# A change to a kernel

A Trainium2 kernel in Tile. Each change is traced through the code before it is run; then its result is given, and at the end why.

## The inputs

From the reference program:

~~~python
D_MODEL = 1024
BATCH = 1
SEQ = 1024
DEPTH = 1
N_MEM = 256
ATTN_HEADS = 8
ATTN_HEAD_DIM = D_MODEL // 16
DILATED_PATTERNS = ((128, 1), (512, 4), (2048, 16))
RET_HEADS = 4
RET_QK_DIM = D_MODEL // 16
RET_V_DIM = D_MODEL // 8
RET_CHUNK = 128
RET_BASE_EXP = 5
ATTN_WIDTH = ATTN_HEADS * ATTN_HEAD_DIM
RET_QK_WIDTH = RET_HEADS * RET_QK_DIM
RET_V_WIDTH = RET_HEADS * RET_V_DIM
MIX_WIDTH = ATTN_WIDTH + RET_V_WIDTH
IN_PROJ_COLS = 3 * ATTN_WIDTH + 2 * RET_QK_WIDTH + 2 * RET_V_WIDTH
MEM_HEADS = 4
MEM_HEAD_DIM = D_MODEL // MEM_HEADS
N_GROUPS = 4
EXPERTS_PER_GROUP = 8
N_EXPERTS = N_GROUPS * EXPERTS_PER_GROUP
EXPERT_TOP_K = 2
EXPERT_FF = D_MODEL // 2
MOE_BLOCK = 128
NORM_EPS = 1e-6
GN_EPS = 1e-5
NEG_INF = -1e30
kernel_name = 'hybrid_dilated_retention_hmoe_encoder'
~~~

The reference program's inputs, by name, type and shape:

~~~text
x: float32 [1, 1024, 1024]
mem: float32 [1, 256, 1024]
norm_mix_w: float32 [1, 1024]
w_in: float32 [1, 1024, 3072]
attn_q_norm_w: float32 [1, 64]
attn_k_norm_w: float32 [1, 64]
ret_decay_f: float32 [1, 4]
ret_decay_b: float32 [1, 4]
ret_gn_w: float32 [1, 512]
w_out: float32 [1, 1024, 1024]
norm_mem_w: float32 [1, 1024]
norm_memkv_w: float32 [1, 1024]
w_mq: float32 [1, 1024, 1024]
w_mkv: float32 [1, 1024, 2048]
mem_q_norm_w: float32 [1, 256]
mem_k_norm_w: float32 [1, 256]
w_mo: float32 [1, 1024, 1024]
norm_moe_w: float32 [1, 1024]
w_group: float32 [1, 1024, 4]
w_router: float32 [1, 4, 1024, 8]
w_exp_gate: float32 [1, 32, 1024, 512]
w_exp_up: float32 [1, 32, 1024, 512]
w_exp_down: float32 [1, 32, 512, 1024]
~~~

## The kernel

This version passes the check below. Parts that the changes do not touch are left out, as marked.

~~~python
import math
from contextlib import ExitStack
import concourse.bass as bass
import concourse.tile as tile
from concourse import mybir
from concourse.bass import ds
from concourse.masks import make_identity
from concourse._compat import with_exitstack
F32 = mybir.dt.float32
F32R = mybir.dt.float32r
BF16 = mybir.dt.bfloat16
I32 = mybir.dt.int32
AF = mybir.ActivationFunctionType
OP = mybir.AluOpType
AX = mybir.AxisListType.X
PSUM = bass.MemoryType.PSUM
DRAM = bass.MemoryType.DRAM
P = 128
S = 1024
D = 1024
NT = S // P
KD = D // P
NMEM = 256
NEXP = 32
# ... lines 25 to 31 left out
PADJ = 16
# ... lines 33 to 60 left out
):
# ... lines 62 to 64 left out
        if dbg is not None and name in dbg:
            nc.sync.dma_start(dbg[name], ap)
    consts = ctx.enter_context(tc.tile_pool(name="consts", bufs=1, reuse_waits="tile"))
    cur = {}
    def sm():
        return cur["small"]
# ... lines 71 to 75 left out
    def bank(tag, bufs, name):
        return cur["psum"].tile([P, 512], F32, tag=tag, bufs=bufs, name=name)
# ... lines 78 to 87 left out
        act.activation(hi, src, AF.Identity, scale=scale)
        dve.scalar_tensor_tensor(lo, src, scale, hi.bitcast(F32), op0=OP.mult, op1=OP.subtract)
    def mm3(ps, ah, al, bh, bl, first, last, **kw):
        pe.matmul(ps, ah, bh, start=first, stop=False, **kw)
        pe.matmul(ps, al, bh, start=False, stop=False, **kw)
        pe.matmul(ps, ah, bl, start=False, stop=last, **kw)
# ... lines 94 to 113 left out
        def __init__(self, src, pool_, name, scale=None):
# ... lines 115 to 156 left out
    lg = consts.tile([P, 8], F32, name="lg")
    with ExitStack() as c1:
# ... lines 159 to 161 left out
        st = c1.enter_context(tc.tile_pool(name="p1st", bufs=2, reuse_waits="tile"))
        cx = c1.enter_context(ExitStack())
        sx = cx.enter_context(tc.tile_pool(name="p1x", bufs=2, side="right", reuse_waits="tile"))
        hTh = big.tile([P, KD, S], F32R, name="hTh")
        hTl = big.tile([P, KD, S], F32R, name="hTl")
        def load_x(u):
            xt = sx.tile([P, D], F32, tag="xt", bufs=3, name=f"xt{u}")
            nc.sync.dma_start(xt, x[u * P:(u + 1) * P, :])
            return xt
        def norm_a(u):
            xt = xts.pop(u) if u in xts else load_x(u)
# ... lines 173 to 175 left out
            rs = sm().tile([P, 1], F32, tag="rs", name=f"rs{u}")
            rsqrt(rs, ss, 1, 1.0 / D, NORM_EPS, "n1")
            xn = sx.tile([P, D], F32, tag="xn", name=f"xn{u}")
            dve.tensor_scalar(xn, xt, rs, None, op0=OP.mult)
            xts["n", u] = xn
        def norm_t(u):
            xn = xts.pop(("n", u))
# ... lines 183 to 188 left out
        def proj(ps, u, w):
            us = slice(u * P, (u + 1) * P)
# ... lines 191 to 208 left out
        Wkv.scale = col_weight(memkvw, KD, "kvw_t")
# ... lines 210 to 212 left out
        def unit_qk(c, u):
# ... lines 214 to 216 left out
            def chain():
# ... lines 218 to 221 left out
                rs = sm().tile([P, 8], F32, tag="rsq", name=f"rsq{c}_{u}")
# ... lines 223 to 225 left out
            def tail():
                pt = bank("tr", 3, f"tq{c}_{u}")
# ... lines 228 to 231 left out
                us = slice(u * P, u * P + P)
# ... lines 233 to 246 left out
        def unit_rqk(c, j):
# ... lines 248 to 269 left out
            def tail():
                if not isk:
                    return
                pt = bank("tr", 3, f"tkd{f}{half}")
# ... lines 274 to 333 left out
        def attn_consts():
            tmpA, tmpF, tmpK = [st.tile([P, 512], F32, tag="po", bufs=3, name=n)[:, 0:384] for n in ("tmpA", "tmpF", "tmpK")]
            tmpI, four = tmpF.bitcast(I32), tmpK.bitcast(I32)
            for r in range(4):
                pool.iota(tmpI[32 * r:32 * r + 32, :256].rearrange("p (k r x) -> p k r x", k=2, r=4),
                          pattern=[[128, 2], [1, 4], [4, 32]], base=-64 - r, channel_multiplier=-4)
# ... lines 340 to 371 left out
        def decay_tables():
# ... lines 373 to 376 left out
            pool.iota(iti.rearrange("p (k r x) -> p k r x", k=2, r=4), pattern=[[128, 2], [1, 4], [4, 32]], base=0,
                      channel_multiplier=0)
# ... lines 379 to 442 left out
    def load_head(hd, pl, pair):
# ... lines 444 to 452 left out
        for i in range(2):
            nc.sync.dma_start(H.kd[i].bitcast(F32), kd_s[i][:, hc].rearrange("(t p) c -> p t c", p=P))
            for r in range(4):
                base = rv_s[i][256 * r:256 * r + 32, hc]
# ... lines 457 to 465 left out
        H.kv, H.W, H.py, H.sq = [None] * 4, {}, {}, {}
# ... lines 467 to 473 left out
    with ExitStack() as c2:
# ... lines 475 to 512 left out
        def v_loads_A(hp):
            for i in range(2):
                for r in range(4):
                    base = v_s[i][r, 0:32, 192 * hp:192 * hp + 192]
                    src = bass.AP(tensor=base.tensor, offset=base.offset, ap=[[768, 32], [32 * 768, 9], [1, 192]])
                    nc.sync.dma_start(vA[i][32 * r:32 * r + 32].bitcast(F32), src)
        def v_loads_B(hp):
            for i in range(2):
                for r in range(4):
                    base = v_s[i][r, PADJ:PADJ + P, 192 * hp:192 * hp + 192]
# ... lines 523 to 650 left out
        def scale(pr, kind, b):
# ... lines 652 to 658 left out
        def finish(pr):
            hp, tA, tB = pr.hp, pr.o["tA"], pr.o["tB"]
            pool.tensor_tensor(tB.rearrange("p (r t y) -> p r t y", r=4, t=NT),
                               tA.rearrange("p (t r y) -> p r t y", r=4, t=NT),
                               tB.rearrange("p (r t y) -> p r t y", r=4, t=NT), OP.add)
# ... lines 664 to 670 left out
        at = {10: [lambda: Hs.append(load_head(0, r0, wraw_pair))]}
        def plan(n, f):
            at.setdefault(n, []).append(f)
        for hp in range(4):
# ... lines 675 to 687 left out
            for i, (kind, b) in enumerate((("A", 0), ("A", 1), ("B", 0), ("B", 1))):
                plan(n + 25 + i, lambda hp=hp, kind=kind, b=b: scale(pairs[hp], kind, b))
# ... lines 690 to 718 left out
    with ExitStack() as c3:
        open_psum(c3, "ps3")
        rc = c3.enter_context(tc.tile_pool(name="rcon", bufs=1, reuse_waits="tile"))
# ... lines 722 to 724 left out
        ones1 = rc.tile([P, 1], F32, name="ones1")
        dve.memset(ones1, 1.0)
        it = rc.tile([P, 2, 256], I32, name="it")
        dpos = rc.tile([P, 2, 256], F32, name="dpos")
        dneg = rc.tile([P, 2, 256], F32, name="dneg")
        for r in range(4):
            for ps_ in range(2):
                pool.iota(it[32 * r:32 * r + 32, ps_].rearrange("p (k r x) -> p k r x", k=2, r=4),
                          pattern=[[128, 2], [1, 4], [4, 32]], base=-128 * ps_ - r, channel_multiplier=-4)
# ... lines 734 to 736 left out
        g256 = rc.tile([P, 4], F32, name="g256")
        for f in range(2):
            rows = slice(64 * f, 64 * f + 64)
            act.activation(g256[rows], lg[rows, 4 * f:4 * f + 4], AF.Exp, scale=256.0)
        F_, B_ = slice(0, 64), slice(64, 128)
        def decay_of(H):
            dve.tensor_scalar(H.Dt, dpos, lg[:, H.hd:H.hd + 1], None, op0=OP.mult)
            dve.scalar_tensor_tensor(H.Dt, dneg, lg[:, 4 + H.hd:5 + H.hd], H.Dt, op0=OP.mult, op1=OP.add)
            act.activation(H.Dt, H.Dt, AF.Exp)
        def chunk_sum(H, c):
            ps = bank("tr", 2, f"kv{H.hd}{c}")
# ... lines 748 to 769 left out
        def ret_scores(H, c):
            hd = H.hd
            cc = slice(256 * c, 256 * c + 256)
            ps = bank("sc", 2, f"rs{hd}{c}")
            for par in range(2):
                kc = slice(256 * c + P * par, 256 * c + P * par + P)
                for j in range(2):
                    pe.matmul(ps[:, 256 * par:256 * par + 256], H.KS[:, kc], H.QQ[j][:, cc], start=j == 0, stop=j == 1)
# ... lines 778 to 782 left out
        def ret_low(H, c):
            w, wh = H.W[c]
            wl = rw.tile([P, 512], F32R, tag="wl", bufs=3, name=f"wl{H.hd}{c}")
            dve.tensor_tensor(wl, w, wh.bitcast(F32), OP.subtract)
            H.W[c] = wh, wl
        def ret_out(H, c):
            hd = H.hd
            hf, ci = divmod(c, 2)
            if ci == 0:
                H.py[hf] = bank("o", 3, f"py{hd}{hf}")
            if c == 0:
                H.yo = rw.tile([P, S], F32, tag="yo", name=f"yo_{hd}")
            cc = slice(256 * c, 256 * c + 256)
            (Sh, Sl), (wh, wl), v, qd = H.S[c], H.W.pop(c), H.v, H.qd
            dst = H.py[hf][:, 256 * ci:256 * ci + 256]
            ops = [(Sh, qd[0][:, cc]), (Sl, qd[0][:, cc]), (Sh, qd[1][:, cc])]
            for par in range(2):
                t = 2 * c + par
                pc = slice(256 * par, 256 * par + 256)
# ... lines 802 to 805 left out
        def ret_gate(H, hf):
# ... lines 807 to 809 left out
            hs = slice(512 * hf, 512 * hf + 512)
            dve.scalar_tensor_tensor(H.yo[:, hs], H.py[hf], gn[:, hd:hd + 1], H.gt[:, hs], op0=OP.mult, op1=OP.mult)
        def ret_var(H, hf):
            if hf == 0:
                H.pv = bank("va", 1, f"pv{H.hd}")
# ... lines 815 to 817 left out
        def ret_rstd(H):
            H.rs = sm().tile([P, NT], F32, tag="grs", name=f"grs{H.hd}")
            rsqrt(H.rs, H.pv[:, 0:NT], NT, 1.0 / P, GN_EPS, "gn")
        def ret_rows(H):
            ps = bank("tr", 2, f"grt{H.hd}")
            pe.transpose(ps[0:NT, 0:P], H.rs, ident)
            H.rT = sm().tile([NT, P], F32, tag="rT", name=f"grT{H.hd}")
            dve.tensor_copy(H.rT, ps[0:NT, 0:P])
        def ret_norm(H):
            hd = H.hd
            ro = rw.tile([P, S], F32, tag="ro", bufs=1, name=f"ro{hd}")
            rov = ro.rearrange("p (r t y) -> p t r y", t=NT, r=4)
            for hf in range(2):
                psR = bank("sc", 2, f"gR{hd}{hf}")
                for i in range(4):
                    c = 4 * hf + i
                    pe.matmul(psR[:, i * P:i * P + P], ident[0:NT, c:c + 1].to_broadcast([NT, P]), H.rT,
# ... lines 835 to 897 left out
    with ExitStack() as c4:
# ... lines 899 to 901 left out
        st = c4.enter_context(tc.tile_pool(name="p4st", bufs=3, reuse_waits="tile"))
        mixh = big.tile([P, KD, S], F32R, name="mixh")
        mixl = big.tile([P, KD, S], F32R, name="mixl")
        Wo.pool = whl
        for k in range(KD):
# ... lines 907 to 912 left out
        for s_ in range(16):
            c, u = divmod(s_, 8)
            us, ccol = slice(u * P, u * P + P), slice(512 * c, 512 * c + 512)
            xt = st.tile([P, 512], F32, tag="xr", name=f"xr{c}_{u}")
            nc.sync.dma_start(xt, x[us, ccol])
            ps = bank("mm", 4, f"po{c}_{u}")
            for k in range(KD):
                wh, wl = Wo.w[c][k]
                mm3(ps, mixh[:, k, us], mixl[:, k, us], wh, wl, k == 0, k == KD - 1)
# ... lines 922 to 925 left out
            dve.tensor_tensor(xt, ps, xt, OP.add)
            nc.sync.dma_start(x1_s[us, ccol], xt)
# ... lines 928 to 930 left out
    prob_s = scratch.tile([S, D], F32, name="prob_s")
    h3_s = scratch.tile([S, D], F32, name="h3_s")
    list_s = scratch.tile([NEXP * CAP, 2], F32, name="list_s")
    xlist_s = scratch.tile([NX * P, 2], F32, name="xlist_s")
    mp = ctx.enter_context(tc.tile_pool(name="moeper", bufs=1, reuse_waits="tile"))
    lists = mp.tile([P, NEXP, 2], F32, name="lists")
    idx = mp.tile([P, NEXP], I32, name="idx")
    masks = mp.tile([P, NT, 2, NEXP], F32, name="masks")
    ranks = mp.tile([P, NT, NEXP], F32, name="ranks")
    ents = mp.tile([P, NT, 2, 2], F32, name="ents")
# ... lines 941 to 944 left out
    with ExitStack() as c5:
        cv = c5.enter_context(ExitStack())
        ck = c5.enter_context(ExitStack())
        vper = cv.enter_context(tc.tile_pool(name="p5v", bufs=1, side="right", reuse_waits="tile"))
        kper = ck.enter_context(tc.tile_pool(name="p5k", bufs=1, side="right", reuse_waits="tile"))
        kT = [kper.tile([P, 8, NMEM], F32R, name=f"kT{i}") for i in range(2)]
        vT = [vper.tile([P, 8, NMEM], F32R, name=f"vT{i}") for i in range(2)]
        def row_norm(st, xt, xn, name):
            ss = sm().tile([P, 1], F32, tag="ss", name=name + "ss")
            act.activation(xn, xt, AF.Square, accum_out=ss)
            rs = sm().tile([P, 1], F32, tag="rs", name=name + "rs")
            rsqrt(rs, ss, 1, 1.0 / D, NORM_EPS, "n1")
            return rs
        def norm_rows(st, xt, name):
            xn = st.tile([P, D], F32, tag="xn", bufs=2, name=name + "xn")
            rs = row_norm(st, xt, xn, name)
            dve.tensor_scalar(xn, xt, rs, None, op0=OP.mult)
            return xn
        def rows_T(xn, name):
            res = []
            for kk in range(2):
                ps = bank("tr", 3, f"{name}tr{kk}")
                for k in range(4):
                    pe.transpose(ps[:, k * P:(k + 1) * P], xn[:, (4 * kk + k) * P:(4 * kk + k + 1) * P], ident)
                res.append(ps)
            return res
        def split_T(hi, lo, banks):
            for kk, ps in enumerate(banks):
                split(hi[:, 4 * kk:4 * kk + 4], lo[:, 4 * kk:4 * kk + 4], ps.rearrange("p (k t) -> p k t", k=4))
        def head_norm(st, ps, name):
            psv = ps.rearrange("p (h d) -> p h d", h=2)
            sq = st.tile([P, 512], F32, tag="sq", bufs=1, name=name + "sq")
            act.activation(sq, ps, AF.Square)
            ss = sm().tile([P, 2], F32, tag="ssm", name=name + "ss")
            dve.tensor_reduce(ss, sq.rearrange("p (h d) -> p h d", h=2), axis=AX, op=OP.add)
            rs = sm().tile([P, 2], F32, tag="rsm", name=name + "rs")
            rsqrt(rs, ss, 2, 1.0 / 256, NORM_EPS, "nm")
            kn = st.tile([P, 512], F32, tag="kn", bufs=2, name=name + "kn")
            dve.tensor_tensor(kn.rearrange("p (h d) -> p h d", h=2), psv, rs[:, :, None].to_broadcast([P, 2, 256]),
                              OP.mult)
            return kn
        def four_T(kn, name):
            pt = bank("tr", 3, name)
            for i in range(4):
                pe.transpose(pt[:, i * P:i * P + P], kn[:, i * P:i * P + P], ident)
            return pt
        with ExitStack() as c7:
            open_psum(c7, "ps7")
            wqp = c7.enter_context(tc.tile_pool(name="p7w", bufs=8, reuse_waits="tile"))
            mw_t = col_weight(memw, KD, "mw_t")
            Wq = Weights(w_mq, wqp, "wq", mw_t)
            with ExitStack() as c6:
                big = c6.enter_context(tc.tile_pool(name="p6big", bufs=1, reuse_waits="tile"))
                whl = c6.enter_context(tc.tile_pool(name="p6whl", bufs=4, reuse_waits="tile"))
                st = c6.enter_context(tc.tile_pool(name="p6st", bufs=2, reuse_waits="tile"))
# ... lines 1000 to 1003 left out
                memh = big.tile([P, KD, NMEM], F32R, name="memh")
                meml = big.tile([P, KD, NMEM], F32R, name="meml")
                xns = []
                for m in range(2):
                    xt = st.tile([P, D], F32, tag="xt", name=f"mt{m}")
                    nc.sync.dma_start(xt, mem[m * P:m * P + P, :])
                    xns.append(norm_rows(st, xt, f"mem{m}"))
                for i in range(2):
                    Wkv.split(0, i)
                for m in range(2):
                    ms = slice(m * P, m * P + P)
                    split_T(memh[:, :, ms], meml[:, :, ms], rows_T(xns[m], f"mem{m}"))
                for i in range(2, 4):
                    Wkv.split(0, i)
                def unit_key(c, m):
                    ms = slice(m * P, m * P + P)
                    ps = bank("mm", 3, f"mk{c}{m}")
                    kn = []
                    def main():
                        for k in range(KD):
                            wh, wl = Wkv.w[c][k]
                            mm3(ps, memh[:, k, ms], meml[:, k, ms], wh, wl, k == 0, k == KD - 1)
# ... lines 1026 to 1033 left out
                def unit_value(c, f2):
                    ps = bank("mm", 3, f"mv{c}{f2}")
                    def main():
                        for fi in range(2):
                            f = 2 * f2 + fi
                            fs = slice(f * P, f * P + P)
                            for k in range(KD):
                                wh, wl = Wkv.w[c][k]
                                mm3(ps[:, 256 * fi:256 * fi + 256], wh[:, fs], wl[:, fs], memh[:, k], meml[:, k],
                                    k == 0, k == KD - 1)
                    def chain():
                        f0 = 4 * (c - 2) + 2 * f2
# ... lines 1046 to 1066 left out
            st = c7.enter_context(tc.tile_pool(name="p7st", bufs=2, reuse_waits="tile"))
            Wm = Weights(w_mo, None, "wm")
            X, HH, QQ_, QP, SP_, PR, KN = {}, {}, {}, {}, {}, {}, {}
            def x1_load(u):
                X[u] = st.tile([P, D], F32, tag="xt", name=f"x1t{u}")
                nc.sync.dma_start(X[u], x1_s[u * P:u * P + P, :])
            def q_feat(u, banks):
                HH[u] = [st.tile([P, KD, P], F32R, tag=f"hh{i}", name=f"hh{i}_{u}") for i in range(2)]
                split_T(HH[u][0], HH[u][1], banks)
            def q_proj(u, c):
                ps = QP[u, c] = bank("mm", 3, f"mq{u}{c}")
                for k in range(KD):
                    wh, wl = Wq.w[c][k]
                    mm3(ps, HH[u][0][:, k], HH[u][1][:, k], wh, wl, k == 0, k == KD - 1)
            def q_norm(u, c):
                KN[u, c] = head_norm(st, QP.pop((u, c)), f"mq{u}{c}")
            def q_T(u, c):
                return four_T(KN.pop((u, c)), f"mqt{u}{c}")
            def q_split(u, c, pt):
                QQ_[u, c] = [st.tile([P, 4, P], F32R, tag=f"qT{i}", name=f"qT{i}_{u}{c}") for i in range(2)]
                split(QQ_[u, c][0], QQ_[u, c][1], pt.rearrange("p (f t) -> p f t", f=4))
            def m_scores(u, c):
                sp = SP_[u, c] = bank("sc", 2, f"ms{u}{c}")
                qh, ql = QQ_.pop((u, c))
# ... lines 1091 to 1095 left out
            def m_softmax(u, c):
                sp = SP_.pop((u, c))
                if c == 0:
                    PR[u] = st.tile([P, 4, NMEM], F32, tag="prob", name=f"prob{u}")
                prob = PR[u]
                mx = sm().tile([P, 2], F32, tag="mmx", name=f"mmx{u}{c}")
                dve.tensor_reduce(mx, sp.rearrange("p (h m) -> p h m", h=2), axis=AX, op=OP.max)
                dve.tensor_scalar(mx, mx, -1.0, None, op0=OP.mult)
                den = sm().tile([P, 2], F32, tag="mden", name=f"mden{u}{c}")
                for h in range(2):
                    act.activation(prob[:, 2 * c + h], sp[:, 256 * h:256 * h + 256], AF.Exp, bias=mx[:, h:h + 1],
                                   accum_out=den[:, h:h + 1])
                dve.reciprocal(den, den)
                dve.tensor_tensor(prob[:, 2 * c:2 * c + 2], prob[:, 2 * c:2 * c + 2],
                                  den[:, :, None].to_broadcast([P, 2, NMEM]), OP.mult)
                if c == 1:
                    nc.sync.dma_start(prob_s[u * P:u * P + P, :], PR.pop(u).rearrange("p h m -> p (h m)"))
            x1_load(0)
            x1_load(1)
            XN = {0: norm_rows(st, X.pop(0), "c0")}
            q_feat(0, rows_T(XN.pop(0), "c0"))
            XN[1] = norm_rows(st, X.pop(1), "c1")
            for u in range(NT + 1):
                if u < NT - 2:
                    x1_load(u + 2)
                tb = rows_T(XN.pop(u + 1), f"c{u + 1}") if u + 1 < NT else None
                if u < NT:
# ... lines 1123 to 1125 left out
                if tb:
                    q_feat(u + 1, tb)
                if u > 0:
                    m_scores(u - 1, 0)
                    pt = q_T(u - 1, 1)
                if u < NT:
                    q_proj(u, 1)
                if u > 0:
                    q_split(u - 1, 1, pt)
                if u < NT:
# ... lines 1136 to 1138 left out
                if u + 2 < NT:
                    XN[u + 2] = norm_rows(st, X.pop(u + 2), f"c{u + 2}")
                if u > 0:
                    m_scores(u - 1, 1)
                if u < NT:
# ... lines 1144 to 1169 left out
                nc.sync.dma_start(dst, src)
        raws = Raws()
        with ExitStack() as c8:
            open_psum(c8, "ps8")
            vwp = c8.enter_context(tc.tile_pool(name="p8vw", bufs=1, reuse_waits="tile"))
            VW = [vwp.tile([P, 8, D], F32R, name=f"VW{i}") for i in range(2)]
            rc = c8.enter_context(tc.tile_pool(name="p8con", bufs=1, reuse_waits="tile"))
            with ExitStack() as c9:
                Wm.pool = c9.enter_context(tc.tile_pool(name="p9whl", bufs=4, reuse_waits="tile"))
                moew_b = rc.tile([P, D], F32, name="moew_b")
                nc.sync.dma_start(moew_b, bass.AP(tensor=moew.tensor, offset=moew.offset, ap=[[0, P], [1, D]]))
                wr = rc.tile([P, KD, 36], F32, name="wr")
                nc.sync.dma_start(wr, w_route.rearrange("(k p) c -> p k c", p=P))
                moew_t = rc.tile([P, KD], F32, name="moew_t")
# ... lines 1184 to 1190 stand in the diff
                onesb = rc.tile([P, P], BF16, name="onesb")
                tl = rc.tile([P, 1], I32, name="tl")
# ... lines 1193 to 1200 stand in the diff
                dve.tensor_copy(tokp, ii[:, 0:NT])
                pool.iota(tl, pattern=[[0, 1]], base=S, channel_multiplier=1)
                dve.tensor_copy(lists[:, :, 0], tl.to_broadcast([P, NEXP]))
                dve.tensor_copy(xlast, tl)
                dve.memset(lists[:, :, 1], 0.0)
                nc.sync.dma_start(list_s.rearrange("(e s) c -> s e c", s=CAP), lists[0:CAP])
                macc = rc.tile([P, NEXP], BF16, name="macc")
                dve.memset(macc, 0.0)
                for c in range(2):
                    cc = slice(512 * c, 512 * c + 512)
                    for h in range(4):
                        if c == 0:
                            Wm.split(0, h)
                        for m in range(2):
                            ms = slice(m * P, m * P + P)
                            ps = bank("mm", 3, f"vw{c}{h}{m}")
                            for dk in range(2):
                                f = 2 * h + dk
                                wh, wl = Wm.w[c][f]
                                mm3(ps, vT[0][:, f, ms], vT[1][:, f, ms], wh, wl, dk == 0, dk == 1)
                            split(VW[0][:, 2 * h + m, cc], VW[1][:, 2 * h + m, cc], ps)
                        if c == 0:
                            Wm.split(1, h)
            cv.close()
            raws.pools[1] = ce.enter_context(tc.tile_pool(name="ew1", bufs=EW1, side="right", reuse_waits="tile")), "ew", EW1
            st = c8.enter_context(tc.tile_pool(name="p8st", bufs=2, reuse_waits="tile"))
            XR, PT, HB, LG, RT, RS = {}, {}, {}, {}, {}, {}
            def p_load(u):
                us = slice(u * P, u * P + P)
                XR[u] = st.tile([P, D], F32, tag="xt", bufs=3, name=f"x1b{u}")
                nc.sync.dma_start(XR[u], x1_s[us, :])
                PR[u] = st.tile([P, D], F32, tag="pr", name=f"prb{u}")
                nc.sync.dma_start(PR[u], prob_s[us, :])
            def p_split(u, banks):
                PT[u] = [st.tile([P, 8, P], F32R, tag=f"pT{i}", name=f"pT{i}_{u}") for i in range(2)]
                split_T(PT[u][0], PT[u][1], banks)
            def y_proj(u, c):
                cc = slice(512 * c, 512 * c + 512)
                ps = bank("mm", 3, f"y{u}{c}")
# ... lines 1240 to 1254 stand in the diff
            def logits(u):
                pl_ = LG[u] = bank("lg", 2, f"lg{u}")
# ... lines 1257 to 1292 stand in the diff
                                      ohg[:, :, None].to_broadcast([P, 4, 8]), oh[:, None, :].to_broadcast([P, 4, 8]),
# ... lines 1294 to 1310 stand in the diff
                dve.tensor_tensor(dst, pr[:, 0:NEXP], dst, OP.add)
                md = sm().tile([P, 2, NEXP], F32, tag="md", name=f"md{u}")
                dve.tensor_tensor(md, masks[:, u], dst[:, None, :].to_broadcast([P, 2, NEXP]), OP.mult)
                di = sm().tile([P, 2], I32, tag="di", name=f"di{u}")
# ... lines 1315 to 1355 stand in the diff
            pe.matmul(pc[:, 0:NEXP], onesb, macc, start=True, stop=True)
            nbi = sm().tile([P, NEXP], I32, tag="nbi", name="nbi")
            dve.tensor_scalar(nblk, pc[:, 0:NEXP], float(-CAP), 0.0, op0=OP.add, op1=OP.max)
            dve.tensor_scalar(nblk, nblk, float(P - 1), None, op0=OP.add)
            dve.tensor_copy(nbi, nblk)
            dve.tensor_scalar(nbi, nbi, 7, None, op0=OP.logical_shift_right)
            dve.tensor_copy(nblk, nbi)
            nxf = sm().tile([P, 1], F32, tag="nxf", name="nxf")
            dve.tensor_reduce(nxf, nblk, axis=AX, op=OP.add)
            dve.tensor_copy(nxi, nxf)
    if dbg is not None and dbg.get("stop") == "2":
        nc.sync.dma_start(dbg["x2"], out)
        nc.sync.dma_start(dbg["h3"], h3_s)
        nc.sync.dma_start(dbg["lists"], lists[0:CAP])
        return
    with ExitStack() as c10:
# ... lines 1372 to 1374 left out
        st = c10.enter_context(tc.tile_pool(name="est", bufs=2, reuse_waits="tile"))
        class Block:
# ... lines 1377 to 1386 left out
            def gather(self):
                pool.indirect_dma_start(out=self.xg[0:self.ns], out_offset=None, in_=h3_s,
                                        in_offset=bass.IndirectOffsetOnAxis(ap=self.ix, axis=0),
                                        bounds_check=S - 1, oob_is_err=False)
            def x_T(self):
                self.xb = []
                ns = self.ns
                for kk in range(2):
                    pt = bank("tr", 2, f"xt{self.n}{kk}")
                    for i in range(4):
                        pe.transpose(pt[:, i * ns:i * ns + ns], self.xg[0:ns, (4 * kk + i) * P:(4 * kk + i + 1) * P],
                                     ident[0:ns, 0:ns])
                    self.xb.append(pt)
            def x_split(self):
                ns = self.ns
                self.x = [st.tile([P, KD, P], F32R, tag=f"x{i}", name=f"x{i}_{self.n}") for i in range(2)]
                for kk in range(2):
                    split(self.x[0][:, 4 * kk:4 * kk + 4, 0:ns], self.x[1][:, 4 * kk:4 * kk + 4, 0:ns],
                          self.xb[kk][:, 0:4 * ns].rearrange("p (f t) -> p f t", f=4))
            def gate_up(self, pre):
                ns = self.ns
                self.ps = [bank("gu", 4, f"p{i}{self.n}") for i in range(2)]
                for i in range(8):
                    if i >= pre:
                        self.split(i)
                    h, l = self.pairs.pop(i)
                    t = i // 2
                    for j in range(2):
                        k = 4 * (t // 2) + 2 * (i % 2) + j
                        mm3(self.ps[t % 2][0:ns], self.x[0][:, k, 0:ns], self.x[1][:, k, 0:ns], h[:, j], l[:, j],
                            k == 0, k == KD - 1)
# ... lines 1418 to 1423 left out
            def h_T(self):
                ns = self.ns
                self.hb = bank("tr", 2, f"ht{self.n}")
# ... lines 1427 to 1433 left out
            def down(self):
                ns = self.ns
                self.py = [bank("y", 2, f"py{self.n}{c}") for c in range(2)]
                for k in range(4):
                    self.split(8 + k)
                    h, l = self.pairs.pop(8 + k)
# ... lines 1440 to 1442 left out
            def put(self):
                ns = self.ns
                yo = st.tile([P, D], F32, tag="yo", name=f"yo{self.n}")
                for c in range(2):
                    act.activation(yo[0:ns, 512 * c:512 * c + 512], self.py[c][0:ns], AF.Identity, scale=self.gate)
                pool.indirect_dma_start(out=out, out_offset=bass.IndirectOffsetOnAxis(ap=self.ix, axis=0),
                                        in_=yo[0:ns], in_offset=None, bounds_check=S - 1, oob_is_err=False,
                                        compute_op=OP.add)
        xgs = [st.tile([P, D], F32, tag=f"xg{i}", bufs=1, name=f"xg{i}") for i in range(2)]
# ... lines 1452 to 1485 left out
        def expert_x(wg, wu, wd, ix, gate):
# ... lines 1487 to 1493 left out
            xg = xc.tile([P, D], F32, tag="xgx", name="xgx")
# ... lines 1495 to 1505 left out
        xc = c10.enter_context(tc.tile_pool(name="xcon", bufs=1, reuse_waits="tile"))
        nx = nc.values_load(nxi[0:1, 0:1], min_val=0, max_val=NX)
        with tc.If(nx > 0):
# ... lines 1509 to 1516 left out
            dve.tensor_tensor(xrow, a, nblk, OP.subtract)
# ... lines 1518 to 1520 left out
            pool.iota(bi, pattern=[[1, NX]], base=0, channel_multiplier=0)
            dve.tensor_copy(bf, bi)
            cmpb = xc.tile([P, NX, NEXP], F32, name="cmpb")
            dve.tensor_tensor(cmpb, a[:, None, :].to_broadcast([P, NX, NEXP]),
                              bf[:, :, None].to_broadcast([P, NX, NEXP]), OP.is_le)
            dve.tensor_reduce(bf, cmpb, axis=AX, op=OP.add)
# ... lines 1527 to 1529 left out
            dve.tensor_copy(xl_[:, :, 0], xlast.to_broadcast([P, NX]))
            dve.memset(xl_[:, :, 1], 0.0)
            nc.sync.dma_start(xlist_s.rearrange("(e s) c -> s e c", s=P), xl_)
            for u in range(NT):
                dst = xc.tile([P, NEXP], F32, tag="xdst", name=f"xdst{u}")
                dve.tensor_scalar(dst, ranks[:, u], float(CAP), 65536.0, op0=OP.is_lt, op1=OP.mult)
                dve.tensor_tensor(dst, dst, ranks[:, u], OP.add)
                dve.tensor_tensor(dst, dst, xrow, OP.add)
                md = xc.tile([P, 2, NEXP], F32, tag="xmd", name=f"xmd{u}")
                dve.tensor_tensor(md, masks[:, u], dst[:, None, :].to_broadcast([P, 2, NEXP]), OP.mult)
                df = xc.tile([P, 2], F32, tag="xdf", name=f"xdf{u}")
                di = xc.tile([P, 2], I32, tag="xdi", name=f"xdi{u}")
                dve.tensor_reduce(df, md, axis=AX, op=OP.add)
                dve.tensor_copy(di, df)
                for j in range(2):
                    pool.indirect_dma_start(out=xlist_s,
                                            out_offset=bass.IndirectOffsetOnAxis(ap=di[:, j:j + 1], axis=0),
                                            in_=ents[:, u, j], in_offset=None, bounds_check=NX * P - 1,
                                            oob_is_err=False)
            with tc.For_i(0, nx, 1) as b:
                eid = nc.values_load(bi[0:1, ds(b, 1)], engines=[mybir.EngineType.SP], min_val=0, max_val=NEXP - 1)
                ent = xc.tile([P, 2], F32, tag="xent", name="xent")
                nc.sync.dma_start(ent, xlist_s[ds(b * P, P), :])
                xi = xc.tile([P, 1], I32, tag="xi", name="xi")
                dve.tensor_copy(xi, ent[:, 0:1])
                expert_x(w_gate[ds(eid, 1)].rearrange("o d f -> (o d) f"),
                       w_up[ds(eid, 1)].rearrange("o d f -> (o d) f"),
                       w_down[ds(eid, 1)].rearrange("o d f -> (o d) f"), xi, ent[:, 1:2])
_OUT_ROWS = S
def kernel(**inputs):
# ... lines 1560 to 1567 left out
    layout = {
        "x": a["x"][0].reshape(S // 4, 4, D).transpose(1, 0, 2).reshape(S, D),
        "mem": a["mem"][0],
        "mixw": cols(a["norm_mix_w"][0], KD),
# ... lines 1572 to 1577 left out
        "memw": cols(a["norm_mem_w"][0], KD),
        "memkvw": cols(a["norm_memkv_w"][0], KD),
# ... lines 1580 to 1585 left out
        "w_route": np.concatenate([a["w_router"][0].transpose(1, 0, 2).reshape(D, NEXP), a["w_group"][0]], axis=1),
# ... lines 1587 to 1596 left out
    args.append(nc.dram_tensor("out_0_dram", (_OUT_ROWS, D), _mybir.dt.float32, kind="ExternalOutput").ap())
# ... lines 1598 to 1601 left out
    return np.ascontiguousarray(y.reshape(4, S // 4, D).transpose(1, 0, 2)).reshape(1, S, D)
~~~

## The check

Each version is built for the chip and then run in the instruction-level simulator with its race detector on. The run must end, and the outputs must be finite and agree with the reference within bounds. A version can fail by a data race, a semaphore race, a deadlock, NaN or inf, wrong values, a read of memory that it has not written, or a refusal by the build. The simulator fills memory that was never written with NaN and refuses most reads of bytes that still belong to an earlier tile. Tile gives a tile its slot at its first write; tiles of one tag take their slots in the order in which the code first writes them, while other ready work may be reordered; a deadlock over slots is found when the kernel is built.

## Change 1, to the kernel above

~~~diff
--- before.py
+++ after.py
@@ -1184,7 +1184,7 @@
                 nc.sync.dma_start(moew_t, moew.rearrange("o (k p) -> (o p) k", p=P))
                 dve.tensor_tensor(wr, wr, moew_t[:, :, None].to_broadcast([P, KD, 36]), OP.mult)
                 ii = rc.tile([P, P], I32, name="ii")
-                io8 = rc.tile([P, 8], F32, name="io8")
+                down8 = rc.tile([P, 8], F32, name="down8")
                 base_e = rc.tile([P, NEXP], F32, name="base_e")
                 tokp = rc.tile([P, NT], F32, name="tokp")
                 before = rc.tile([P, P], BF16, name="before")
@@ -1193,8 +1193,8 @@
                 dve.memset(onesb, 1.0)
                 pool.iota(ii, pattern=[[1, P]], base=0, channel_multiplier=-1)
                 dve.tensor_scalar(before, ii, 0.0, None, op0=OP.is_gt)
-                pool.iota(ii[:, 0:8], pattern=[[1, 8]], base=0, channel_multiplier=0)
-                dve.tensor_copy(io8, ii[:, 0:8])
+                pool.iota(ii[:, 0:8], pattern=[[-1, 8]], base=8, channel_multiplier=0)
+                dve.tensor_copy(down8, ii[:, 0:8])
                 pool.iota(ii[:, 0:NEXP], pattern=[[CAP, NEXP]], base=0, channel_multiplier=0)
                 dve.tensor_copy(base_e, ii[:, 0:NEXP])
                 pool.iota(ii[:, 0:NT], pattern=[[P, NT]], base=0, channel_multiplier=1)
@@ -1240,15 +1240,15 @@
                 for f in range(8):
                     mm3(ps, PT[u][0][:, f], PT[u][1][:, f], VW[0][:, f, cc], VW[1][:, f, cc], f == 0, f == 7)
                 return ps
+            def h_rms(u):
+                h3 = HB["n", u] = st.tile([P, D], F32, tag="h3", name=f"h3{u}")
+                RS[u] = row_norm(st, XR[u], h3, f"e{u}")
             def h_norm(u):
-                xt = XR.pop(u)
-                nc.sync.dma_start(out[u * P:u * P + P, :], xt)
-                h3 = st.tile([P, D], F32, tag="h3", name=f"h3{u}")
-                rs = RS[u] = row_norm(st, xt, h3, f"e{u}")
+                xt, h3 = XR.pop(u), HB.pop(("n", u))
                 dve.scalar_tensor_tensor(h3.rearrange("t (k p) -> t p k", k=KD), xt.rearrange("t (p k) -> t p k", k=KD),
-                                         rs, moew_b.rearrange("t (p k) -> t p k", k=KD), op0=OP.mult, op1=OP.mult)
+                                         RS[u], moew_b.rearrange("t (p k) -> t p k", k=KD), op0=OP.mult, op1=OP.mult)
                 nc.sync.dma_start(h3_s[u * P:u * P + P, :], h3)
-            def h_feat(u, banks):
+            def x_feat(u, banks):
                 hT = HB[u] = st.tile([P, KD, P], F32, tag="h3T", bufs=1, name=f"h3T{u}")
                 for kk, pt in enumerate(banks):
                     act.activation(hT[:, 4 * kk:4 * kk + 4], pt.rearrange("p (f t) -> p f t", f=4), AF.Copy)
@@ -1257,36 +1257,30 @@
                 hT = HB.pop(u)
                 for k in range(KD):
                     pe.matmul(pl_[:, 0:36], hT[:, k], wr[:, k], start=k == 0, stop=k == KD - 1)
-            def first_max(u, v, iota, width, tag, m):
+            def first_max(u, v, width, tag, m):
                 dve.tensor_reduce(m, v, axis=AX, op=OP.max)
                 t = sm().tile([P, width], F32, tag=tag + "t", name=f"{tag}t{u}")
                 mn = sm().tile([P, 1], F32, tag=tag + "m", name=f"{tag}m{u}")
                 oh = sm().tile([P, width], F32, tag=tag + "o", name=f"{tag}o{u}")
-                dve.tensor_scalar(t, v, m, -16.0, op0=OP.is_equal, op1=OP.mult)
-                dve.tensor_tensor(t, t, iota, OP.add)
-                dve.tensor_reduce(mn, t, axis=AX, op=OP.min)
+                dve.scalar_tensor_tensor(t, v, m, down8[:, 0:width], op0=OP.is_equal, op1=OP.mult)
+                dve.tensor_reduce(mn, t, axis=AX, op=OP.max)
                 dve.tensor_scalar(oh, t, mn, None, op0=OP.is_equal)
                 return oh
             def choose(u):
                 lgt = sm().tile([P, 36], F32, tag="lgt", name=f"lgt{u}")
-                dve.tensor_scalar(lgt, LG.pop(u)[:, 0:36], RS.pop(u), None, op0=OP.mult)
+                dve.tensor_copy(lgt, LG.pop(u)[:, 0:36])
                 sc = sm().tile([P, 8], F32, tag="rsc", name=f"rsc{u}")
                 gv = lgt[:, 32:36]
-                ohg = first_max(u, gv, io8[:, 0:4], 4, "fg", sc[:, 0:1])
-                eg = sm().tile([P, 4], F32, tag="eg", name=f"eg{u}")
-                dve.tensor_scalar(eg, gv, sc[:, 0:1], None, op0=OP.subtract)
-                act.activation(eg, eg, AF.Exp, accum_out=sc[:, 1:2])
+                ohg = first_max(u, gv, 4, "fg", sc[:, 0:1])
                 t84 = sm().tile([P, 8, 4], F32, tag="t84", name=f"t84{u}")
                 es = sm().tile([P, 8], F32, tag="es", name=f"es{u}")
                 dve.tensor_tensor(t84, lgt[:, 0:32].rearrange("p (g j) -> p j g", g=4),
                                   ohg[:, None, :].to_broadcast([P, 8, 4]), OP.mult)
                 dve.tensor_reduce(es, t84, axis=AX, op=OP.add)
-                oh1 = first_max(u, es, io8, 8, "f1", sc[:, 2:3])
+                oh1 = first_max(u, es, 8, "f1", sc[:, 2:3])
                 e2 = sm().tile([P, 8], F32, tag="e2", name=f"e2{u}")
                 dve.scalar_tensor_tensor(e2, oh1, -3.0e38, es, op0=OP.mult, op1=OP.add)
-                oh2 = first_max(u, e2, io8, 8, "f2", sc[:, 3:4])
-                dve.tensor_tensor(sc[:, 4:5], sc[:, 3:4], sc[:, 2:3], OP.subtract)
-                act.activation(sc[:, 4:5], sc[:, 4:5], AF.Exp)
+                oh2 = first_max(u, e2, 8, "f2", sc[:, 3:4])
                 mkf = masks[:, u]
                 for j, oh in enumerate((oh1, oh2)):
                     dve.tensor_tensor(mkf[:, j].rearrange("p (g e) -> p g e", g=4),
@@ -1294,17 +1288,25 @@
                                       OP.mult)
                 mb = RT[u] = sm().tile([P, NEXP], BF16, tag="mb", name=f"mb{u}")
                 dve.tensor_tensor(mb, mkf[:, 0], mkf[:, 1], OP.add)
-                dve.tensor_scalar(sc[:, 5:6], sc[:, 4:5], 1.0, None, op0=OP.add)
-                dve.tensor_tensor(sc[:, 5:6], sc[:, 5:6], sc[:, 1:2], OP.mult)
-                ent = ents[:, u]
+                LG["g", u] = lgt, sc
+            def gates(u):
+                lgt, sc = LG.pop(("g", u))
+                rs, ent = RS[u], ents[:, u]
+                eg = sm().tile([P, 5], F32, tag="eg", name=f"eg{u}")
+                dve.tensor_scalar(eg[:, 0:4], lgt[:, 32:36], sc[:, 0:1], None, op0=OP.subtract)
+                dve.tensor_tensor(eg[:, 4:5], sc[:, 3:4], sc[:, 2:3], OP.subtract)
+                act.activation(eg, eg, AF.Exp, scale=rs)
+                dve.tensor_reduce(sc[:, 1:2], eg[:, 0:4], axis=AX, op=OP.add)
+                dve.scalar_tensor_tensor(sc[:, 5:6], eg[:, 4:5], 1.0, sc[:, 1:2], op0=OP.add, op1=OP.mult)
                 dve.reciprocal(ent[:, 0, 1:2], sc[:, 5:6])
-                dve.tensor_tensor(ent[:, 1, 1:2], ent[:, 0, 1:2], sc[:, 4:5], OP.mult)
-                dve.tensor_copy(ent[:, :, 0], tokp[:, u:u + 1].to_broadcast([P, 2]))
+                dve.tensor_tensor(ent[:, 1, 1:2], ent[:, 0, 1:2], eg[:, 4:5], OP.mult)
+            def rank(u):
+                pr = LG["r", u] = bank("lg", 2, f"pr{u}")
+                pe.matmul(pr[:, 0:NEXP], before, RT[u], start=True, stop=False)
+                pe.matmul(pr[:, 0:NEXP], onesb, macc, start=False, stop=True)
+                pool.tensor_tensor(macc, macc, RT.pop(u), OP.add)
             def place(u):
-                mb = RT.pop(u)
-                pr = bank("lg", 2, f"pr{u}")
-                pe.matmul(pr[:, 0:NEXP], before, mb, start=True, stop=False)
-                pe.matmul(pr[:, 0:NEXP], onesb, macc, start=False, stop=True)
+                pr = LG.pop(("r", u))
                 dst = sm().tile([P, NEXP], F32, tag="dst", name=f"dst{u}")
                 dve.tensor_scalar(dst, pr[:, 0:NEXP], float(CAP), 65536.0, op0=OP.is_ge, op1=OP.mult)
                 dve.tensor_tensor(dst, dst, base_e, OP.add)
@@ -1315,41 +1317,56 @@
                 df = sm().tile([P, 2], F32, tag="df", name=f"df{u}")
                 dve.tensor_reduce(df, md, axis=AX, op=OP.add)
                 dve.tensor_copy(di, df)
+                dve.tensor_copy(ranks[:, u], pr[:, 0:NEXP])
                 for j in range(2):
                     pool.indirect_dma_start(out=list_s, out_offset=bass.IndirectOffsetOnAxis(ap=di[:, j:j + 1], axis=0),
                                             in_=ents[:, u, j], in_offset=None, bounds_check=NEXP * CAP - 1,
                                             oob_is_err=False)
-                dve.tensor_copy(ranks[:, u], pr[:, 0:NEXP])
-                dve.tensor_tensor(macc, macc, mb, OP.add)
+            def residual(u, c, ps):
+                cc = slice(512 * c, 512 * c + 512)
+                dve.tensor_tensor(XR[u][:, cc], ps, XR[u][:, cc], OP.add)
             with tc.manual_schedule():
+                for u in range(NT):
+                    pool.tensor_copy(ents[:, u, :, 0], tokp[:, u:u + 1].to_broadcast([P, 2]))
                 p_load(0)
                 p_load(1)
                 p_split(0, rows_T(PR.pop(0), "pt0"))
                 for u in range(NT + 1):
+                    last = u == NT
                     if u + 2 < NT:
                         p_load(u + 2)
+                    if u > 0:
+                        nc.sync.dma_start(out[(u - 1) * P:u * P, :], XR[u - 1])
                     for _ in range(2):
                         if raws.n < 4 + EW1:
                             raws.load_next()
-                    tb = rows_T(PR.pop(u + 1), f"pt{u + 1}") if u + 1 < NT else None
-                    if u < NT:
+                    if u + 1 < NT:
+                        tb = rows_T(PR.pop(u + 1), f"pt{u + 1}")
+                    if u > 0:
+                        xb = rows_T(XR[u - 1], f"xt{u - 1}")
+                    if not last:
                         ps = y_proj(u, 0)
+                    if u + 1 < NT:
+                        p_split(u + 1, tb)
+                    if u > 1:
+                        place(u - 2)
                     if u > 0:
+                        x_feat(u - 1, xb)
+                        h_rms(u - 1)
                         logits(u - 1)
-                    if tb:
-                        p_split(u + 1, tb)
+                        if not last:
+                            h_norm(u - 1)
+                    if not last:
+                        residual(u, 0, ps)
+                        ps = y_proj(u, 1)
                     if u > 0:
                         choose(u - 1)
-                    if u < NT:
-                        dve.tensor_tensor(XR[u][:, 0:512], ps, XR[u][:, 0:512], OP.add)
-                        ps = y_proj(u, 1)
-                    if u > 0:
-                        place(u - 1)
-                    if u < NT:
-                        dve.tensor_tensor(XR[u][:, 512:], ps, XR[u][:, 512:], OP.add)
-                        xt = XR[u]
-                        h_norm(u)
-                        h_feat(u, rows_T(xt, f"h3t{u}"))
+                        gates(u - 1)
+                        rank(u - 1)
+                    if not last:
+                        residual(u, 1, ps)
+                place(NT - 1)
+                h_norm(NT - 1)
             nc.sync.dma_start(lists[0:CAP], list_s.rearrange("(e s) c -> s e c", s=CAP))
             dve.tensor_copy(idx[0:CAP], lists[0:CAP, :, 0])
             pc = bank("lg", 2, "pcnt")
~~~

### Trace

**1. The diff, hunk by hunk.**
- Constants: `io8` becomes `down8` [P, 8], filled by a descending `iota` on `ii[:, 0:8]`.
- `h_norm` splits into `h_rms` and `h_norm`; the store to `out` leaves it; `h_feat` is renamed `x_feat`. Tags `h3`, `xt`, `rs`, `ss`.
- `first_max` uses `down8` and a max; `choose` copies logits unscaled.
- New `gates` (tag `eg`, now [P, 5]) and `rank` (PSUM tag `lg`, `macc` add moved to `pool`).
- `place`: the `ranks` copy moves up.
- Loop: `ents[:, u, :, 0]` is written by `pool` up front; calls are reordered; `residual` is new. PSUM tags `tr` (3), `mm` (3), `lg` (2).

**2. `first_max`.** `pattern=[[-1, 8]], base=8` gives 8, 7, …, 1. `t = (v == m) * down8` is 0 off the maximum and 8 − i on it. The max of `t` picks the smallest i, and `mn` ≥ 1 keeps the zeros out of `oh`. For width 4 the factors are 8, 7, 6, 5. The tie-break equals the old one, −16 + i with min. All operands start at partition 0.

**3. Scaling.** Does dropping `rs` from `lgt` change anything? `rs` is positive, so every argmax is unchanged, apart from rounding ties. In `e2`, −3.0e38 plus a small logit stays finite. `gates` forms `gv − max` and `m2 − m1`, and `Exp` with `scale=rs` gives exp(rs·difference), the old values. Both writes cover `eg` columns 0:4 and 4:5 before the activation reads all five. `(eg4 + 1) * sc[:, 1:2]` is the old denominator, and the second gate multiplies by `eg[:, 4:5]`. `RS[u-1]` is set by `h_rms(u-1)` earlier in the same trip, and its last reader, `gates` or the closing `h_norm(7)`, precedes any later `rs` tile in code order.

**4. Operand legality.** The Trainium skill, "PSUM — Partial Sum Buffer", states that GpSimd cannot touch PSUM. `pool.tensor_tensor(macc, macc, RT.pop(u), OP.add)` has `macc` from `rc` and `mb` from `sm()`, both SBUF bf16, and counts stay at 8 or below, exact in bf16. `pool.tensor_copy` reads `tokp` and writes `ents`, both SBUF. Each core works on its own partitions in these two. `residual` has one PSUM input only. `ents[:, u, :, 0]` is written before the loop and `ents[:, u, j, 1]` by `gates(u)`, one trip before `place(u)` scatters them.

**5. Which tokens are placed?** `place(u - 2)` runs for u = 2…8, covering 0…6, and `place(NT - 1)` covers 7. `rank(u - 1)` runs for u = 1…8, covering 0…7. `rank(u)` reads `macc` in its second matmul before its own add, so that matmul counts only earlier tiles, as before. `h_norm(u - 1)` covers 0…6 in trips 1…7 and the tail covers 7. The store to `out` covers rows of tiles 0…7 in trips 1…8, each after both `residual` calls of the trip before.

**6. Tag `lg`, 2 banks.** First writes: trip 1 `lg0`, `pr0`; trip 2 `lg1`, `pr1`; trip 8 `lg7`, `pr7`; then `pcnt`. `lg1` needs the bank of `lg0`, freed by `choose(0)` in trip 1. `pr1` needs the bank of `pr0`, freed by `place(0)` earlier in trip 2. `pcnt` follows `choose(7)`. No writer precedes the reader that frees its bank.

**7. Tag `xt`, `bufs=3`.** The life of `XR[u]` has grown. Before the change `h_norm(u)` popped it in trip u, so `p_load(u + 2)` met at most `XR[u]` and `XR[u+1]` alive. Now `XR[u-1]` is read in trip u.
- Trip 0: `p_load(2)` takes the third slot; `x1b0`, `x1b1`, `x1b2` are all alive.
- Trip 1: `p_load(3)` issues `nc.sync.dma_start(XR[u], x1_s[us, :])`, a fourth `xt` tile. It can only get the slot of `x1b0`; `x1b1` and `x1b2` live longer still.
- `x1b0` is released only after all its readers, among them `rows_T(XR[0])`, `h_rms(0)`, `h_norm(0)`, and `nc.sync.dma_start(out[(u - 1) * P:u * P, :], XR[u - 1])`.
- That store stands after `p_load(u + 2)` in the code, on the same `nc.sync` queue.

Is there a cycle? The load of `x1b3` holds for the release of `x1b0`. The release needs the store to `out`. The Trainium skill, "DMA: Bandwidth & Descriptors", states that DMA engines do not hold on semaphores and that the issuing sequencer does so before dispatch. If the sync stream keeps code order, the load blocks the sequencer and the store behind it is never issued. The block sits under `with tc.manual_schedule():`, whose name points to code order; the Trainium skill does not say what it does. Outside such a block, ready work such as the store may be moved ahead, which would break the cycle. The old order had the `out` store of tile u−1 in trip u−1, ahead of `p_load(u + 2)`, so the passing version never posed this case. The same pattern repeats in trips 2…5.

**8. Tag `tr`, 3 banks.** In trip 1 `tb = rows_T(PR.pop(2))` writes two banks and `xb = rows_T(XR[0])` writes two more. The fourth needs the first bank of `tb`, freed by `p_split(2, tb)`, which stands later in the code but runs on `act` and `dve` through `split`. Does the split depend on PE work behind the blocked transposes? It writes `PT[2]`, tags `pT0`, `pT1` with 2 slots; the slot of `PT[0]` was freed by `y_proj(0, 1)` in trip 0. No `act` or `dve` instruction stands between `residual(0, 1)` and `p_split(2)`. On the engines this resolves. It is still a fourth tile whose freeing reader is written after it.

**9. Remaining tags.** `h3` has 2 slots: `h_rms(7)` writes in trip 8 while only `h3` of tile 6 may still be in its store. `h3T` with `bufs=1` is written by `x_feat` and read by `logits` in the same trip. `mm`: `y(u, 0)` and `y(u, 1)` are each read by `residual` in the same trip. `mb` is read by `rank` in the trip that writes it. The depth of the `small` pool is left out. No pool grows except `eg` by one column.

**10. Weighing.** The arithmetic, coverage and operands hold. The first fault is in step 7: in trip 1 four `xt` tiles are needed against `bufs=3`, and the store that helps free `x1b0` is written after the load that needs its slot, on the same sync queue. Step 8 is a possible second stall, later in the same trip. The version survives only if the store is issued ahead of the load despite `manual_schedule`. The forecast is a deadlock over the `xt` slots, found when the kernel is built.

Verdict before the run: it deadlocks (chance of passing: 17 in 100).

### Result

The version deadlocked.

~~~text
DeadlockException: Deadlock detected!
Tile x1b3_9400 (needed by I-9401, InstDMACopy from kernel.py::1231) is waiting for a slot of tag 'xt' of pool 'p8st' (bufs=3); all of that tag's slots are held by x1b0_9300, x1b1_9304, x1b2_9324.
If the tiles on a line above must be live at the same time, raise bufs= for their tag or give some of them another tag.
  line 1615, in kernel: with _tile.TileContext(nc) as tc:
~~~

## Trying a fix

Step 7 found it: `x1b3` is the fourth `xt` tile, written by trip 1's `p_load(3)` against `bufs=3`, while `x1b0`, `x1b1`, `x1b2` hold the slots. The load must follow `h_norm(u - 1)`; this needs no SBUF. Step 8's `tr` order is the same slip and is mended too.

~~~diff
--- before.py
+++ after.py
@@ -1334,6 +1334,4 @@
                 for u in range(NT + 1):
                     last = u == NT
-                    if u + 2 < NT:
-                        p_load(u + 2)
                     if u > 0:
                         nc.sync.dma_start(out[(u - 1) * P:u * P, :], XR[u - 1])
@@ -1343,10 +1341,9 @@
                     if u + 1 < NT:
                         tb = rows_T(PR.pop(u + 1), f"pt{u + 1}")
+                        p_split(u + 1, tb)
                     if u > 0:
                         xb = rows_T(XR[u - 1], f"xt{u - 1}")
                     if not last:
                         ps = y_proj(u, 0)
-                    if u + 1 < NT:
-                        p_split(u + 1, tb)
                     if u > 1:
                         place(u - 2)
@@ -1357,4 +1354,6 @@
                         if not last:
                             h_norm(u - 1)
+                    if u + 2 < NT:
+                        p_load(u + 2)
                     if not last:
                         residual(u, 0, ps)
~~~

Every reader of `x1b0`, the store to `out` included, now stands before the load of `x1b3`, and later trips repeat this. `PR[u + 2]` is still loaded before trip u + 1 transposes it. `p_split` now frees `tr` banks before `xb` needs a fourth, without changing the order on any one engine. No tile grows. The unprinted depths of the `small` pool and any hidden race or value fault remain the risk. Chance of passing: 86 in 100.

The patched version passed the check.

The run confirms that the slots now suffice; the patched version was not run on a chip. The patch cures the fault for the check. It gives up issuing both loads at the top of the trip; `prb{u}` shares no tag with `xt`, and the transposes that free the slot of `prb{u + 2}` stand in trip u − 1, so by the code that load could have stayed there. "The load must follow" says more than the runs show: with `bufs=3`, placing the load right behind the store to `out`, before the readers on other engines, was not tried. A fourth slot is another place to mend, its space unprinted. No run tested the `p_split` hunk alone, so "the same slip" is unproven.

## Why change 1 failed

The message shows the first write of `x1b3` waiting for a slot of its tag while three tiles hold them all. A holder is released only after all of its accesses, its last readers included. Before the change, `h_norm(u)` popped the tile and stored it to `out` in its own trip, and its transposes were issued there too. The load at the top of the next trip therefore met two live tiles, and three slots were enough.

On a chip. The build stops while the instructions are being ordered, so no program exists and nothing reaches a chip.

The trace in hindsight. The forecast was right, and step 7 decided it. Its reading of `tc.manual_schedule()` was a guess. The result settles that the slot was not freed for the load, but not which reader was blocked. Step 8's possible second stall, four `tr` tiles against three banks, was not run alone: the patched version moves `p_split(u + 1, tb)` ahead of the second pair of transposes in the same try, so its pass does not show whether the old order would have stalled. Step 9 left the depth of the `small` pool open, as that line is not printed; the patched version passed with it as it stands.

To carry over. When a reordering moves a tile's last readers into the next trip of a prefetching loop, count the live tiles of that tag at the prefetch line against `bufs`. If the count exceeds `bufs`, writing the readers that free the oldest slot before the load that needs it is a safe order. It is not shown to be needed for every reader: the fault is a reader that cannot run until that load has run.
